# A change to a kernel

A Trainium2 kernel in Tile. Each change is traced through the code before it is run; then its result is given, and at the end why.

## The inputs

From the reference program:

~~~python
D_MODEL = 1024
BATCH = 1
SEQ = 128
DEPTH = 2
DEC_BATCH = 1
DEC_SEQ = 512
PAST_LEN = 128
GRID_W = 64
MLA_HEADS = 6
MLA_NOPE = 64
MLA_ROPE = 32
MLA_DV = 64
MLA_KV_RANK = 128
DIFF_HEADS = 6
DIFF_DH = 32
DIFF_DV = 2 * DIFF_DH
FOURIER_GROUPS = 4
FOURIER_GROUP_W = 64
FOURIER_WIDTH = FOURIER_GROUPS * FOURIER_GROUP_W
MIX_WIDTH = MLA_HEADS * MLA_DV + DIFF_HEADS * DIFF_DV + FOURIER_WIDTH
D_FF = 2816
CONV_W = 3
ROPE_BASE = 10000.0
Q_BLOCK = 128
EPS = 1e-6
MLA_SCALE = (MLA_NOPE + MLA_ROPE) ** -0.5
DIFF_SCALE = DIFF_DH ** -0.5
_MLA_Q_END = MLA_HEADS * (MLA_NOPE + MLA_ROPE)
_CKV_END = _MLA_Q_END + MLA_KV_RANK
_KROPE_END = _CKV_END + MLA_ROPE
_DQ_END = _KROPE_END + DIFF_HEADS * 2 * DIFF_DH
_DK_END = _DQ_END + DIFF_HEADS * 2 * DIFF_DH
_DV_END = _DK_END + DIFF_HEADS * DIFF_DV
IN_COLS = _DV_END + FOURIER_WIDTH
IN_SPLITS = (_MLA_Q_END, _CKV_END, _KROPE_END, _DQ_END, _DK_END, _DV_END)
kernel_name = "hybrid_mla_diffattn_fnet_prefix_dit_step"
~~~

The reference program's inputs, by name, type and shape:

~~~text
x_prompt: float32 [1, 128, 1024]
x_sample: float32 [1, 512, 1024]
c: float32 [1, 1024]
cache_mla_ckv: float32 [1, 2, 128, 128]
cache_mla_krope: float32 [1, 2, 128, 32]
cache_diff_k: float32 [1, 2, 128, 6, 64]
cache_diff_v: float32 [1, 2, 128, 6, 64]
c_ctx: float32 [1024]
w_ada: float32 [2, 1024, 6144]
b_ada: float32 [2, 6144]
g_mix_norm: float32 [2, 1024]
g_ffn_norm: float32 [2, 1024]
w_in: float32 [2, 1024, 2144]
g_kv_norm: float32 [2, 128]
w_uk: float32 [2, 128, 384]
w_uv: float32 [2, 128, 384]
lam_q1: float32 [2, 32]
lam_k1: float32 [2, 32]
lam_q2: float32 [2, 32]
lam_k2: float32 [2, 32]
g_diff_subln: float32 [2, 64]
w_out: float32 [2, 1024, 1024]
w_up: float32 [2, 1024, 5632]
w_conv: float32 [2, 3, 5632]
w_down: float32 [2, 2816, 1024]
g_final: float32 [1024]
~~~

## The kernel

This version passes the check below. Parts that the changes do not touch are left out, as marked.

~~~python
import itertools
import math
from contextlib import ExitStack, contextmanager
import numpy as np
import concourse.bass as bass
import concourse.tile as tile
from concourse import mybir
from concourse.masks import make_identity
from concourse._compat import with_exitstack
F32 = mybir.dt.float32
F32R = mybir.dt.float32r
BF16 = mybir.dt.bfloat16
AF = mybir.ActivationFunctionType
ALU = mybir.AluOpType
AX = mybir.AxisListType
DRAM = bass.MemoryType.DRAM
PSUM = bass.MemoryType.PSUM
P = 128
L = 2
D = 1024
NC_TOK = 128
NL_TOK = 512
TW = 642
LO = 130
HW = 646
NK = 8
NPAIR = 3
NFF = 22
EPS = 1e-6
MLA_SCALE = 96 ** -0.5
DIFF_SCALE = 32 ** -0.5
FGROUPS = ((0, 8), (8, 8), (16, 6))
KW = 768
QW = 512 + TW
BW = 512 + 128 + TW
@with_exitstack
def backbone_kernel(ctx: ExitStack, tc: tile.TileContext, A, O):
    nc = tc.nc
    gp = ctx.enter_context(tc.tile_pool(name="gp", bufs=1))
    dp = ctx.enter_context(tc.tile_pool(name="dp", bufs=1, space=DRAM))
    gps = ctx.enter_context(tc.tile_pool(name="gps", bufs=1, space=PSUM))
    def tpt(nm):
        return gps.tile([P, 512], F32, name=nm, tag="tp", bufs=2)
    def const(name, shape):
        t = gp.tile(shape, F32, name="c_" + name)
        nc.sync.dma_start(out=t, in_=A[name])
        return t
# ... lines 48 to 51 left out
    ident = gp.tile([P, P], F32, name="ident")
    make_identity(nc, ident)
    ones = gp.tile([P, 1], F32, name="ones")
    nc.vector.memset(ones, 1.0)
    onesr = gp.tile([1, P], F32, name="onesr")
    nc.vector.memset(onesr, 1.0)
    nhalf = gp.tile([P, 16], F32, name="nhalf")
    nc.vector.memset(nhalf, -0.5)
    mods = gp.tile([P, L, 48, 2], F32, name="mods")
    gain = gp.tile([P, L, 2, NK, 2], F32, name="gain")
    C = {}
    def late_consts(tmp):
# ... lines 64 to 69 left out
        lamt = tmp("lamt")[:, :L * 64].rearrange("p (l a d) -> p l a d", l=L, a=2)
        nc.vector.tensor_tensor(out=lamt, in0=lam[:, :, 0::2, :], in1=lam[:, :, 1::2, :], op=ALU.mult)
        lams = gp.tile([P, L, 2], F32, name="lams")
        nc.vector.tensor_reduce(out=lams, in_=lamt, axis=AX.X, op=ALU.add)
        nc.scalar.activation(out=lams, in_=lams, func=AF.Exp)
        neglam = gp.tile([P, L], F32, name="neglam")
        nc.vector.tensor_tensor(out=neglam, in0=lams[:, :, 1], in1=lams[:, :, 0], op=ALU.subtract)
        gs = gp.tile([P, L], F32, name="gs")
        for l in range(L):
            li = 0.8 - 0.6 * math.exp(-0.3 * l)
            nc.vector.tensor_scalar(out=neglam[:, l:l + 1], in0=neglam[:, l:l + 1], scalar1=-li, scalar2=None,
                                    op0=ALU.add)
            nc.vector.tensor_scalar(out=gs[:, l:l + 1], in0=C["g_sub"][:, l:l + 1], scalar1=1.0 - li, scalar2=None,
                                    op0=ALU.mult)
        C["neglam"], C["gs"] = neglam, gs
    @contextmanager
    def later(n):
        p = tc.cur_priority
        tc.cur_priority = p + n
        yield
        tc.cur_priority -= n
    def hi_lo(hi, lo, src, lo_eng=None):
        nc.scalar.copy(out=hi, in_=src)
        (lo_eng or nc.vector).tensor_tensor(out=lo, in0=src, in1=hi.bitcast(F32), op=ALU.subtract)
    def raw_tile(pool=None, bufs=2):
        return (pool or gp).tile([P, 1024], F32, name="raw", tag="raw", bufs=bufs)
    def weight(src, n, lo_eng=None, pool=None, bufs=2, rpool=None):
        raw = raw_tile(rpool, 2 if rpool is None else 1)
        nc.sync.dma_start(out=raw[:, :n], in_=src)
        hi = (pool or gp).tile([P, 1024], F32R, name="whi", tag="whi", bufs=bufs)
        lo = (pool or gp).tile([P, 1024], F32R, name="wlo", tag="wlo", bufs=bufs)
        hi_lo(hi[:, :n], lo[:, :n], raw[:, :n], lo_eng)
        return hi, lo
    def on(c):
        return nc.gpsimd if c == "P" else nc.vector
    def mm3(out, lh, ll, rh, rl, first, last):
        nc.tensor.matmul(out, lhsT=lh, rhs=rh, start=first, stop=False)
        nc.tensor.matmul(out, lhsT=lh, rhs=rl, start=False, stop=False)
        nc.tensor.matmul(out, lhsT=ll, rhs=rh, start=False, stop=last)
    def h_tiles(l, tag):
        hh = [gp.tile([P, HW], F32R, name=f"hh{k}_{tag}{l}", tag=f"hh{k}") for k in range(NK)]
        hl = [gp.tile([P, HW], F32R, name=f"hl{k}_{tag}{l}", tag=f"hl{k}") for k in range(NK)]
        return hh, hl
    def ada_cond(t):
        nc.sync.dma_start(out=t, in_=A["cond"].unsqueeze(0).to_broadcast([P, 2, D]))
        nc.scalar.activation(out=t, in_=t, func=AF.Silu)
        return t
    def ada_dve(l, j, wt, scond, junk):
        nc.sync.dma_start(out=wt, in_=A["w_adaT"][l, j])
        for c in range(2):
            nc.vector.tensor_tensor_reduce(
                out=junk, in0=wt, in1=scond[:, c], op0=ALU.mult, op1=ALU.add,
                scale=1.0, scalar=0.0, accum_out=mods[:, l, j, c:c + 1])
        nc.vector.tensor_scalar(out=mods[:, l, j], in0=mods[:, l, j], scalar1=bada[:, l, j:j + 1], scalar2=None,
                                op0=ALU.add)
    def ada_pool(l, j, wt, scond, prod):
        nc.sync.dma_start(out=wt, in_=A["w_adaT"][l, j])
        for c in range(2):
            nc.gpsimd.tensor_tensor(out=prod[:, c], in0=wt, in1=scond[:, c], op=ALU.mult)
            nc.scalar.activation(out=prod[:, c], in_=prod[:, c], func=AF.Copy, accum_out=mods[:, l, j, c:c + 1])
        nc.vector.tensor_scalar(out=mods[:, l, j], in0=mods[:, l, j], scalar1=bada[:, l, j:j + 1], scalar2=None,
                                op0=ALU.add)
    def ada_pe(j, wt, t):
        nc.sync.dma_start(out=wt, in_=A["w_ada0"][j])
        w = t[:, :2 * ADA_REP].rearrange("p (a c) -> p a c", c=2)
        for k in range(NK):
            nc.tensor.matmul(w, lhsT=wt[:, 128 * k:128 * k + 128],
                             rhs=scT[:, k].unsqueeze(1).to_broadcast([P, ADA_REP, 2]), start=k == 0, stop=k == NK - 1)
        nc.vector.tensor_scalar(out=mods[:, 0, j], in0=t[:, :2], scalar1=bada[:, 0, j:j + 1], scalar2=None, op0=ALU.add)
    def make_gain(l, n, k0=0, k1=NK):
        g = gmix if n == 0 else C["g_ffn"]
        for c in range(2):
            nc.vector.scalar_tensor_tensor(
                out=gain[:, l, n, k0:k1, c], in0=mods[:, l, 24 * n + 8 + k0:24 * n + 8 + k1, c], scalar=1.0,
                in1=g[:, l, k0:k1], op0=ALU.add, op1=ALU.mult)
    SEG = ((0, 128, 0), (LO, 512, 1))
    def rstd_bcast(sq, rhs, n, width, pool, eps=None, lat=None):
        pc, pl = tpt("rsc"), (lat or tpt)("rsl")
        for i in range(5):
            c0 = 0 if i == 0 else LO + 128 * (i - 1)
            nc.tensor.matmul(pc[:, 256 + n * i:256 + n * i + n], lhsT=sq[:, c0:c0 + 128], rhs=rhs, start=True, stop=True)
        ms = pool.tile([P, 10], F32, name="ms", tag="ms")
        if eps is None:
            nc.vector.tensor_scalar(out=ms[:, :5 * n], in0=pc[:, 256:256 + 5 * n], scalar1=1.0 / width, scalar2=EPS,
                                    op0=ALU.mult, op1=ALU.add)
        else:
            nc.vector.scalar_tensor_tensor(out=ms[:, :5 * n], in0=pc[:, 256:256 + 5 * n], scalar=1.0 / width, in1=eps,
                                           op0=ALU.mult, op1=ALU.add)
        rs = pool.tile([P, 10], F32, name="rs", tag="rs")
        nc.gpsimd.tensor_tensor(out=rs[:, :5 * n], in0=ms[:, :5 * n], in1=nhalf[:, :5 * n], op=ALU.pow)
        rb = pool.tile([P, 642], F32, name="rb", tag="t640")
        for i0, i1 in ((0, 1), (1, 5)):
            nc.vector.tensor_copy(
                rb[:, 128 * i0:128 * i1].rearrange("p (a b) -> p a b", b=128 // n),
                rs[:, n * i0:n * i1].unsqueeze(2).to_broadcast([P, n * (i1 - i0), 128 // n]))
            for i in range(i0, i1):
                o = pc[:, 0:128] if i == 0 else pl[:, 128 * (i - 1):128 * i]
                nc.tensor.matmul(o, lhsT=rb[:, 128 * i:128 * i + 128], rhs=ident, start=True, stop=True)
        return pc[:, 0:128], pl
    def sumsq(acc, xm, m, pool, o, w, eng=None):
        if m == 0:
            nc.scalar.activation(out=acc[:, o:o + w], in_=xm[:, o:o + w], func=AF.Square)
            return acc
        sq = pool.tile([P, 642], F32, name="sq", tag="t640")
        nc.scalar.activation(out=sq[:, o:o + w], in_=xm[:, o:o + w], func=AF.Square)
        if m < NK - 1:
            (eng or nc.gpsimd).tensor_tensor(out=acc[:, o:o + w], in0=acc[:, o:o + w], in1=sq[:, o:o + w], op=ALU.add)
        return sq
    def stats(hf, bd, sqs, pool):
        pc = tpt("rsh")
        toks = ((0, LO, bd - 128), (bd, bd + 128, TW - 128))[hf]
        for i, c0 in enumerate(toks):
            for n, q in enumerate(sqs):
                nc.tensor.matmul(pc[:, 400 + i:401 + i], lhsT=q[:, c0:c0 + 128], rhs=ones,
                                 start=n == 0, stop=n == len(sqs) - 1)
        ms = pool.tile([P, 10], F32, name="ms", tag="ms")
        nc.vector.tensor_scalar(out=ms[:, :3], in0=pc[:, 400:403], scalar1=1.0 / D, scalar2=EPS,
                                op0=ALU.mult, op1=ALU.add)
        rs = pool.tile([P, 10], F32, name="rs", tag="rs")
        nc.gpsimd.tensor_tensor(out=rs[:, :3], in0=ms[:, :3], in1=nhalf[:, :3], op=ALU.pow)
        rb = pool.tile([P, 642], F32, name="rb", tag="t640")
        nc.vector.tensor_copy(rb[:, :384].rearrange("p (a b) -> p a b", b=128),
                              rs[:, :3].unsqueeze(2).to_broadcast([P, 3, 128]))
        for i, n in enumerate((128, 128, bd - LO - 128 if hf == 0 else TW - bd - 256)):
            nc.tensor.matmul(pc[:, 128 * i:128 * i + n], lhsT=rb[:, 128 * i:128 * i + 128], rhs=ident[:, 128 - n:128],
                             start=True, stop=True)
        if hf == 0:
            return (0, 128, 0, pc[:, 0:128]), (LO, bd - LO, 1, pc[:, 128:128 + bd - LO])
        return ((bd, TW - bd, 1, pc[:, 0:TW - bd]),)
    def modulate(l, n, k, x, rb, hh, hl, pool, lo_pool=False):
        first = rb[0][0] == 0
        for t in (hh, hl):
            for z in ((0, 130) if first else (644,)):
                nc.gpsimd.memset(t[:, z:z + 2].bitcast(F32), 0.0)
        tt = pool.tile([P, 642], F32, name="nt", tag="t640")
        for o, w, c, r in rb:
            t = tt[:, o:o + w]
            nc.vector.scalar_tensor_tensor(out=t, in0=x[:, o:o + w], scalar=gain[:, l, n, k, c:c + 1],
                                           in1=r, op0=ALU.mult, op1=ALU.mult)
            sh = mods[:, l, 24 * n + k, c:c + 1]
            hi, lo = hh[:, o + 2:o + 2 + w], hl[:, o + 2:o + 2 + w]
            if lo_pool:
                nc.scalar.activation(out=t, in_=t, func=AF.Identity, bias=sh, scale=1.0)
                hi_lo(hi, lo, t, nc.gpsimd)
                continue
            nc.scalar.activation(out=hi, in_=t, func=AF.Identity, bias=sh, scale=1.0)
            nc.vector.scalar_tensor_tensor(out=lo, in0=t, scalar=sh, in1=hi.bitcast(F32),
                                           op0=ALU.add, op1=ALU.subtract)
    def attention(l, xs, rb, close_x):
        with tc.tile_pool(name=f"at{l}", bufs=1, side="left", reuse_waits="tile") as ap, \
                tc.tile_pool(name=f"ap{l}", bufs=1, space=PSUM, reuse_waits="tile") as pp:
            dk = [dp.tile([3, P, KW], F32, name=f"dk{p}_{l}") for p in range(NPAIR)]
            dq = [dp.tile([3, P, QW], F32, name=f"dq{p}_{l}") for p in range(NPAIR)]
            mq = dp.tile([6, P, 2, TW], F32, name=f"mq_{l}")
            mk = dp.tile([6, P, 2, KW], F32, name=f"mk_{l}")
            def t640(nm):
                return ap.tile([P, 642], F32, name=nm, tag="t640", bufs=T640_BUFS)
            def rtt(nm):
                return ap.tile([P, 642], F32, name=nm, tag="rt", bufs=RT_BUFS)
            def att(nm):
                return ap.tile([P, 642], F32, name=nm, tag="at", bufs=2)
            def avt(nm):
                return pp.tile([P, 512], F32, name=nm, tag="av", bufs=1)
            class Sm:
                def __init__(self, big):
                    self.big = big
                def tile(self, s, d, name, tag):
                    return self.big(name) if tag == "t640" else ap.tile(s, d, name=name, tag=tag, bufs=2)
            sm, sma = Sm(rtt), Sm(att)
            hh, hl = h_tiles(l, "n")
            def one(nm):
                return ap.tile([P, 2], F32, name=nm, tag=nm, bufs=8)
            def mmt(nm):
                return pp.tile([P, 512], F32, name=nm, tag="mm", bufs=1)
            def sct(nm):
                return pp.tile([P, 1024], F32, name=nm, tag="sc", bufs=2)
            def base():
                return ap.tile([P, 2, BW], F32R, name="base", tag="base", bufs=2)
            PH = ((2, 320), (322, 322))
            def proj(j, wide=False, mid=None, dst=None, scale=None):
                hi, lo = weight(A["w_in"][l, j], 1024, on(W_ENG[j]))
                ps = []
# ... lines 252 to 265 left out
                return ps
            def evac(dst, ps, scale=None, only=None):
                for i, ((o, w), s) in enumerate(zip(PH, ps)):
                    if only is not None and i != only:
                        continue
                    if scale is None:
                        nc.scalar.copy(out=dst[:, o - 2:o - 2 + w], in_=s)
                    else:
                        nc.scalar.activation(out=dst[:, o - 2:o - 2 + w], in_=s, func=AF.Copy, scale=scale)
# ... lines 275 to 288 left out
            def x32t():
                return ap.tile([P, BW], F32, name="x32", tag="x32", bufs=2)
# ... lines 291 to 303 left out
            def diff_q(p, wide=False, ps=None, mid=None):
                x = x32t()
                if ps:
                    evac(x[:, 512:512 + TW], ps, DIFF_SCALE)
                else:
                    proj(2 * p + 1, wide, mid, x[:, 512:512 + TW], DIFF_SCALE)
                rotate(x, 512 + LO, 2 * p + 1, p < PE_ROT)
                b = base()
                hi_lo(b[:, 0, :QW], b[:, 1, :QW], x[:, :QW], on(B_ENG[2 * p + 1]))
                nc.sync.dma_start(out=dq[p][1:3].rearrange("s d n -> d s n"), in_=b[:, :, :QW].bitcast(F32))
                nc.sync.dma_start(out=dq[p][0], in_=b[:, 0, :QW].bitcast(F32))
# ... lines 315 to 332 left out
                        def to(r, c):
                            return [(mq[0:4, r, s, c].rearrange("h d n -> d h n"), b[:, s])]
                    else:
                        def to(r, c):
                            return [(mq[4 + e, r, s, c], b[e::4, s]) for e in range(2)]
# ... lines 338 to 341 left out
            def mla_qnope(p, mid=None):
                x = rtt("qn")
                proj(9 + p, False, mid, x, MLA_SCALE)
                b = base()
                hi_lo(b[:, 0, :TW], b[:, 1, :TW], x, on(B_ENG[9 + p]))
                for e in range(2):
                    nc.sync.dma_start(out=mq[2 * p + e][0:64], in_=b[64 * e:64 * e + 64, :, :TW].bitcast(F32))
            def vvt(nm):
                return ap.tile([P, 6, 4, 64], F32R, name=nm, tag="VV", bufs=NPAIR)
            def v_split(vv, kt, src, eng=None):
                for i, t in enumerate(vv):
                    s = src[:, 128 * i:128 * i + 128].rearrange("p (e d) -> p e d", e=2)
                    hi, lo = t[:, kt, 0::3, :], t[:, kt, 1:3, :]
                    nc.scalar.copy(out=hi, in_=s)
                    (eng or nc.vector).tensor_tensor(out=lo, in0=s, in1=hi.bitcast(F32), op=ALU.subtract)
            def norm_first(before):
                get = lambda: [weight(A["w_in"][l, j], 1024) for j in range(2)]
                ws = get() if l else None
                ps = [sct("pk"), sct("pq")]
                for n in range(2 * NK):
                    hf, k = (n // NK, n % NK) if l else (n % 2, n // 2)
                    c0, w = PH[hf]
                    if l == 0 and hf == 0:
                        before(k)
                        ws = ws or get()
                    modulate(l, 0, k, xs[k], rb[hf], hh[k], hl[k], sm if l else Sm(t640), MOD_ENG[l][n] == "P")
                    s = slice(128 * k, 128 * k + 128)
                    r = slice(c0, c0 + w)
                    for (hi, lo), t in zip(ws, ps):
                        mm3(t[:, 512 * hf:512 * hf + w], hi[:, s], lo[:, s], hh[k][:, r], hl[k][:, r],
                            k == 0, k == NK - 1)
                return [[t[:, 512 * hf:512 * hf + w] for hf, (c0, w) in enumerate(PH)] for t in ps]
            def diff_v():
                vv = [vvt(f"VVd{p}") for p in range(NPAIR)]
                s0, s1, s2 = sct("vps0"), sct("vps1"), avt("vps2")
                ps = [s0[:, 0:384], s0[:, 512:896], s1[:, 0:384], s1[:, 512:896], s2[:, :384]]
                for i in range(4):
                    hi, lo = weight(A["w_v"][l, i], 768)
                    for t in range(5):
                        for k in (2 * i, 2 * i + 1):
                            c0 = 132 + 128 * t if t < 4 else 2
                            s = slice(c0, c0 + 128)
                            w = slice(384 * (k % 2), 384 * (k % 2) + 384)
                            mm3(ps[t], hh[k][:, s], hl[k][:, s], hi[:, w], lo[:, w], k == 0, k == NK - 1)
                        if i == 3 and t < 4:
                            v_split(vv, t, ps[t])
                vo = t640("vo")[:, :384]
                nc.scalar.copy(out=vo, in_=ps[4])
                v_split(vv, 5, vo, nc.gpsimd)
                nc.sync.dma_start(out=O["dv"][l], in_=vo)
                vc = t640("vc")[:, :384]
                nc.sync.dma_start(out=vc, in_=A["cache_dv"][l])
                v_split(vv, 4, vc, nc.gpsimd)
                return vv
            def soft(s_in, p_out, s_out):
                nm = one("nm")[:, 0:1]
                ax = AX.X if len(s_in.shape) == 2 else AX.XY
                nc.vector.tensor_reduce(out=nm, in_=s_in, axis=ax, op=ALU.max, negate=True)
                nc.scalar.activation(out=p_out, in_=s_in, func=AF.Exp, bias=nm, scale=1.0, accum_out=s_out)
            def combine(Ps, ss, w, qt):
                r = one("r")[:, 0:1]
                nc.vector.reciprocal(out=r, in_=ss[-1])
                if len(Ps) == 1:
                    on(N_ENG[qt]).tensor_scalar(out=Ps[0][:, :w], in0=Ps[0][:, :w], scalar1=r, scalar2=1.0,
                                            op0=ALU.mult, op1=ALU.mult)
                else:
                    c = one("c")[:, 0:1]
                    eng = nc.gpsimd if qt in COMB else nc.vector
                    eng.tensor_scalar(out=c, in0=r, scalar1=ss[0], scalar2=C["neglam"][:, l:l + 1],
                                      op0=ALU.mult, op1=ALU.mult)
                    if qt in COMB:
                        eng.tensor_scalar(out=Ps[1][:, :w], in0=Ps[1][:, :w], scalar1=c, scalar2=1.0,
                                          op0=ALU.mult, op1=ALU.mult)
                        eng.tensor_tensor(out=Ps[0][:, :w], in0=Ps[1][:, :w], in1=Ps[0][:, :w], op=ALU.add)
                    else:
                        eng.scalar_tensor_tensor(out=Ps[0][:, :w], in0=Ps[1][:, :w], scalar=c,
                                                 in1=Ps[0][:, :w], op0=ALU.mult, op1=ALU.add)
                return Ps[0]
            def attend(nmap, scores, vv, p, e, of, sums=None):
# ... lines 421 to 436 left out
                for half in range(2):
                    a = [block(2 * half), block(2 * half + 1)]
                    ac = block(4) if half == 1 else None
                    for b0 in (0, 2, 4):
# ... lines 441 to 449 left out
                        th = ap.tile([P, 512], F32R, name="th", tag="th", bufs=PT_BUFS)
                        tl = ap.tile([P, 512], F32R, name="tl", tag="tl", bufs=PT_BUFS)
# ... lines 452 to 468 left out
            def qtile():
                return xp[0].tile([P, 2 * QW], F32R, name="qs", tag="qs", bufs=2)
            def ktile():
                return ap.tile([P, 2 * KW], F32R, name="ks", tag="ks", bufs=2)
            def diff_head(p, e, of, sums):
                qs = qtile().rearrange("p (m n) -> p m n", m=2)
                ks = ktile().rearrange("p (m n) -> p m n", m=2)
                for t, d in ((ks, dk), (qs, dq)):
                    d = d[p].rearrange("s (d e m) n -> e (s d) m n", e=2, m=2)
                    nc.gpsimd.dma_start(out=t[0:96], in_=d[e])
                def scores(i, qt, sc):
                    if qt == 4:
                        nc.tensor.matmul(sc[:, :128], lhsT=qs[0:96, i, 512:640], rhs=ks[0:96, i, 640:768],
                                         start=True, stop=True)
                        return sc[:, :128], 128
                    nc.tensor.matmul(sc[:, 0:512], lhsT=qs[0:96, i, 128 * qt:128 * qt + 128],
                                     rhs=ks[0:96, i, 0:512], start=True, stop=True)
                    c0 = 512 + LO + 128 * qt
                    nc.tensor.matmul(sc[:, 512:640], lhsT=qs[0:96, i, c0:c0 + 128],
                                     rhs=ks[0:96, i, 512:640], start=True, stop=True)
                    return sc[:, :640], 640
                attend(2, scores, VV[p], p, e, of, sums)
            def oft():
                of = ap.tile([P, TW], F32, name="of", tag="of", bufs=OF_BUFS)
                nc.gpsimd.memset(of[:, 128:130], 0.0)
                return of
            def hd(c, e):
                return c[0], e, c[1], c[2]
            def diff_start(p):
                return oft(), ap.tile([P, 10], F32, name="sums", tag="sums", bufs=2)
            def diff_end(p, of, sums):
                sq = att("dsq")
                nc.scalar.activation(out=sq, in_=of, func=AF.Square)
                eps = ap.tile([P, 10], F32, name="eps", tag="eps", bufs=2)
                nc.vector.scalar_tensor_tensor(out=eps, in0=sums, scalar=EPS, in1=sums, op0=ALU.mult, op1=ALU.mult)
                rb = rstd_bcast(sq, C["sel"], 2, 64, sma, eps, avt)
                for o, w, c in SEG:
                    nc.vector.scalar_tensor_tensor(out=of[:, o:o + w], in0=of[:, o:o + w], scalar=C["gs"][:, l:l + 1],
                                                   in1=rb[c], op0=ALU.mult, op1=ALU.mult)
            def mla_ckv(wide=False):
                ckv = xp[0].tile([P, 2, KW], F32R, name="ckv")
# ... lines 510 to 561 left out
                def scores(i, qt, sc):
                    if qt == 4:
                        s = slice(0, 128)
                        mm3(sc[:, :128], q[:, 0, s], q[:, 1, s], k[:, 0, 640:768], k[:, 1, 640:768], True, True)
                        return sc[:, :128], 128
                    s = slice(LO + 128 * qt, LO + 128 * qt + 128)
                    for hf in range(2):
                        c = slice(320 * hf, 320 * hf + 320)
                        mm3(sc[:, 512 * hf:512 * hf + 320], q[:, 0, s], q[:, 1, s],
                            k[:, 0, c], k[:, 1, c], True, True)
                    return sc.rearrange("p (a b) -> p a b", a=2)[:, :, :320], 640
                attend(1, scores, vv, p, e, of)
            def put(p, of, oh, ol):
                hi_lo(oh[p][:, 2:2 + TW], ol[p][:, 2:2 + TW], of, on(O_ENG[p]))
            def fourier_u(mid):
                u = ap.tile([P, 2, 2, 642], F32R, name="uT", tag="base", bufs=2)
# ... lines 578 to 589 left out
            def fourier(u, oh, ol):
                ta = ap.tile([P, 2, 512], F32R, name="ta", tag="x32", bufs=2)
                nc.gpsimd.dma_start(out=ta, in_=A["dft_a"])
                tb = ap.tile([P, 2, 1282], F32R, name="tb", tag="base", bufs=2)
# ... lines 594 to 597 left out
                def ypair(n):
                    return (ap.tile([P, 642], F32R, name="yh", tag="rt", bufs=RT_BUFS)[:, :n],
                            ap.tile([P, 642], F32R, name="yl", tag="rt", bufs=RT_BUFS)[:, :n])
                def left(g, c):
                    return u[:, 0, g, c], u[:, 1, g, c]
# ... lines 603 to 616 left out
                rh = ap.tile([1, 256], F32R, name="rowh")
                rl = ap.tile([1, 256], F32R, name="rowl")
# ... lines 619 to 651 left out
            if l == 0:
                scond = ap.tile([P, 2, BW], F32, name="scond", tag="base", bufs=2)[:, :, :D]
                crow = ap.tile([1, 2 * BW], F32, name="crow", tag="base", bufs=2)[:, :2 * D]
# ... lines 655 to 662 left out
                junk = ap.tile([P, 2 * 642], BF16, name="junk0", tag="t640", bufs=T640_BUFS)[:, :D]
                prod = ap.tile([P, 2, BW], F32, name="prod", tag="base", bufs=2)[:, :, :D]
                slots = iter((("VV", 6 * 256, NPAIR), ("ks", 2 * KW, 2), ("x32", BW, 2), ("VV", 6 * 256, NPAIR),
                              ("ks", 2 * KW, 2), ("x32", BW, 2), ("VV", 6 * 256, NPAIR)) * 3)
                def before(k):
                    for j, eng in zip((k, 8 + k), ADA_ENG[k]):
                        tag, n, b = next(slots)
                        t = ap.tile([P, n], F32, name="ada0", tag=tag, bufs=b)[:, :D]
                        if eng == "P":
                            ada_pe(j, t, (avt if j % 2 else mmt)("adaps"))
                        elif eng == "V":
                            ada_dve(0, j, t, scond, junk)
                        else:
                            ada_pool(0, j, t, scond, prod)
                    make_gain(0, 0, k, k + 1)
            pk, pq = norm_first(before)
            close_x()
            xp = [tc.tile_pool(name=f"ax{l}", bufs=1, side="right", reuse_waits="tile")]
# ... lines 681 to 686 left out
            VV = diff_v()
            gates = list(range(16, 24)) if l == 0 else []
            def gate(n):
                for _ in range(min(n, len(gates))):
                    w, t = raw_tile(), mmt("ada2p")
                    with later(FILL):
                        ada_pe(gates.pop(0), w, t)
            z = x32t()
            nc.gpsimd.memset(z, 0.0)
            for s in range(2):
                for r, c in ((slice(64, 96), slice(512, KW)), (slice(96, 128), slice(0, 512))):
                    nc.sync.dma_start(out=mk[:, r, s, c].rearrange("h d n -> d h n"),
                                      in_=z[0:32, 0:c.stop - c.start].unsqueeze(1).to_broadcast([32, 6, c.stop - c.start]))
            diff_k(1, True)
            mla_ckv(True)
            vv, of, c, g, ws = [], {}, {}, None, []
            job = {"q": diff_q, "k": diff_k, "n": mla_qnope}
            for t in SEQ[l].split():
                a, p = t[0], int(t[1]) if len(t) > 1 and t[1].isdigit() else 0
                m = g if t[-1] == "+" else None
                if a == "d":
                    if t[2] == "0":
                        c[p] = diff_start(p)
                    diff_head(p, int(t[2]), *c[p])
                elif a == "m":
                    if t[2] == "0":
                        of[p] = oft()
                    mla_head(p, int(t[2]), vv[p], of[p])
# ... lines 715 to 736 left out
                elif a == "w":
                    ws.append(weight(A["w_out"][l, p], 1024, on(WO_ENG[l][p])))
            xg.__exit__(None, None, None)
            return oh, ol, ws
    xspill = dp.tile([NK, P, TW], F32, name="xspill")
    def residual(x, ps, o, w, gate):
        nc.vector.scalar_tensor_tensor(out=x[:, o:o + w], in0=ps, scalar=gate, in1=x[:, o:o + w],
                                       op0=ALU.mult, op1=ALU.add)
    def x_pool(nm):
        g = tc.tile_pool(name=nm, bufs=1, side="right", reuse_waits="tile")
        p = g.__enter__()
        xs = [p.tile([P, TW], F32, name=f"x{m}_{nm}") for m in range(NK)]
        acc = lambda: p.tile([P, TW], F32, name="acc_" + nm, tag="acc")
        return xs, acc, lambda: g.__exit__(None, None, None)
    def first():
        xs, accs, close = x_pool("xin")
        class Pl:
            n = 0
            def tile(self, s, d, name, tag):
                if tag != "t640":
                    return gp.tile(s, d, name=name, tag=tag, bufs=2)
                self.n += 1
                return gp.tile([P, HW], d, name=f"{name}{self.n}", tag=f"hl{7 - self.n % 6}")
        pl = Pl()
        acc = accs()
# ... lines 762 to 764 left out
        rb = [stats(hf, 321, [acc, sq], pl) for hf in range(2)]
        return xs, rb, close
    def ffn(l, oh, ol, ws):
        xs, accs, close = x_pool(f"x{l}")
        with tc.tile_pool(name=f"ff{l}", bufs=1, side="left", reuse_waits="tile") as fp, \
                tc.tile_pool(name=f"fps{l}", bufs=1, space=PSUM, reuse_waits="tile") as pf, ExitStack() as fpx:
            class Pl:
                def tile(self, s, d, name, tag):
                    return fp.tile(s, d, name=name, tag=name, bufs=FB.get(name, 2))
            pool = Pl()
            turn = itertools.count()
            def weight3(src, n):
                p = fp if next(turn) % 3 == 2 else None
                return weight(src, n, None, p, 1 if p else 2, p)
            wconv = fp.tile([P, NFF, 2, 3], F32, name="wconv")
            nc.sync.dma_start(out=wconv, in_=A["w_conv"][:, l])
            def pst(nm):
                return pf.tile([P, 512], F32, name=nm, tag="f", bufs=6)
            def ada_list(js, xpool=None, engs=""):
                scond = ada_cond(fp.tile([P, 2, D], F32, name="scond", tag="scond"))
                junk = fp.tile([P, D], BF16, name="junk", tag="junk")
                if "P" in engs:
                    prod = xpool.tile([P, 2, D], F32, name="prod", tag="prod")
                def step(n):
                    for _ in range(min(n, len(js))):
                        ll, j = js.pop(0)
                        wt = (xpool if xpool and j % 2 else fp).tile([P, D], F32, name="ada", tag="ada", bufs=ADA_BUFS)
                        if engs[j - 24:j - 23] == "P":
                            ada_pool(ll, j, wt, scond, prod)
                        else:
                            ada_dve(ll, j, wt, scond, junk)
                return step
            def load_x(m0, m1):
                for m in range(m0, m1):
                    nc.sync.dma_start(out=xs[m], in_=A["xT"][m] if l == 0 else xspill[m])
            load_x(0, XL)
            acc = accs()
            with tc.tile_pool(name=f"wo{l}", bufs=1, side="left", reuse_waits="tile") as wop:
                ws, rb = list(ws), []
                step = lambda n: None
                if l == 0:
                    step = ada_list([(l, j) for j in range(24, 40)], wop, ADA2_ENG)
                step(ADA2_STEP[0])
                for hf, (c0, w) in enumerate(((0, 322), (322, 320))):
                    for m in range(NK):
                        if hf == 0:
                            if m > 1:
                                ws.append(weight(A["w_out"][l, m], 1024, on(WO_ENG[l][m]), wop, NK - 2, fp if m % 3 == RAWX else None))
                            load_x(max(m, XL), m + 1)
                        t = pst("wo")[:, :w]
                        r = slice(2 + c0, 2 + c0 + w)
                        for k in (3, 4, 5, 6, 7, 0, 1, 2):
                            s = slice(128 * k, 128 * k + 128)
                            mm3(t, ws[m][0][:, s], ws[m][1][:, s], oh[k][:, r], ol[k][:, r], k == 3, k == 2)
                        gt = mods[:, l, 16 + m]
                        if hf == 0:
                            residual(xs[m], t[:, 0:128], 0, 128, gt[:, 0:1])
                            residual(xs[m], t[:, LO:322], LO, 192, gt[:, 1:2])
                        else:
                            residual(xs[m], t, 322, 320, gt[:, 1:2])
                        sq = sumsq(acc, xs[m], m, pool, c0, w)
                        if hf == 0:
                            step(ADA2_STEP[m + 1])
                    rb.append(stats(hf, 322, [acc, sq], pool))
                    step(16)
                    if hf == 0:
                        make_gain(l, 1)
                    for k in range(NK):
                        modulate(l, 1, k, xs[k], rb[hf], oh[k], ol[k], pool, MOD2_ENG[l][8 * hf + k] == "P")
                hh, hl = oh, ol
            gpl = fpx.enter_context(tc.tile_pool(name=f"fg{l}", bufs=1, side="left", reuse_waits="tile"))
            step = lambda n: None
            if l + 1 < L:
                step = ada_list([(l, j) for j in range(40, 48)] + [(l + 1, j) for j in range(48)])
            acc = accs()
            for f0, nf in FGROUPS:
                G = []
                for j in range(f0, f0 + nf):
                    c = []
                    for gv in range(2):
                        wh, wl = weight3(A["w_up"][l, j, gv], 1024)
                        ct = gpl.tile([P, 2, 322], F32, name="cg" if gv == 0 else "cv", tag=f"c{gv}", bufs=2)
                        cw = wconv[:, j, gv]
                        for hf in range(2):
                            t = pst("up")[:, :324]
                            r = slice(322 * hf, 322 * hf + 324)
                            for k in range(NK):
                                s = slice(128 * k, 128 * k + 128)
                                mm3(t, wh[:, s], wl[:, s], hh[k][:, r], hl[k][:, r], k == 0, k == NK - 1)
                            d = ct[:, hf]
                            nc.scalar.activation(out=d, in_=t[:, 1:323], func=AF.Copy, scale=cw[:, 1:2])
                            nc.vector.scalar_tensor_tensor(out=d, in0=t[:, 0:322], scalar=cw[:, 0:1], in1=d,
                                                           op0=ALU.mult, op1=ALU.add)
                            nc.vector.scalar_tensor_tensor(out=d, in0=t[:, 2:324], scalar=cw[:, 2:3], in1=d,
                                                           op0=ALU.mult, op1=ALU.add)
                        c.append(ct)
                    nc.scalar.activation(out=c[0], in_=c[0], func=AF.Silu)
                    nc.gpsimd.tensor_tensor(out=c[0], in0=c[0], in1=c[1], op=ALU.mult)
                    gh = gpl.tile([P, 2, 322], F32R, name="gh", tag="gh", bufs=GV_BUFS)
                    gl = gpl.tile([P, 2, 322], F32R, name="gl", tag="gl", bufs=GV_BUFS)
                    hi_lo(gh, gl, c[0], nc.gpsimd)
                    G.append((gh, gl))
                    step(3)
                if f0 + nf == NFF:
                    step(48)
                    if l + 1 < L:
                        make_gain(l + 1, 0)
                last = f0 + nf == NFF
                for hs in ((0,), (1,)) if last else ((0, 1),):
                    for m in range(NK):
                        wh, wl = weight3(A["w_down"][l, m, :, 128 * f0:128 * (f0 + nf)], 128 * nf)
                        gt = mods[:, l, 40 + m]
                        for hf in hs:
                            t = pst("dn")[:, :322]
                            for j in range(nf):
                                s = slice(128 * j, 128 * j + 128)
                                mm3(t, wh[:, s], wl[:, s], G[j][0][:, hf], G[j][1][:, hf], j == 0, j == nf - 1)
                            if hf == 0:
                                residual(xs[m], t[:, 1:129], 0, 128, gt[:, 0:1])
                                residual(xs[m], t[:, 131:322], LO, 191, gt[:, 1:2])
                            else:
                                residual(xs[m], t[:, 0:321], 321, 321, gt[:, 1:2])
                            if last:
                                sq = sumsq(acc, xs[m], m, pool, 321 * hf, 321)
                        if l + 1 < L and hs == (1,):
                            nc.sync.dma_start(out=xspill[m], in_=xs[m])
                    if last:
                        rb[hs[0]] = stats(hs[0], 321, [acc, sq], pool)
                        if l + 1 == L:
                            for k in range(NK):
                                y = pool.tile([P, 642], F32, name="y", tag="t640")
                                for o, w, c, r in rb[hs[0]]:
                                    nc.vector.scalar_tensor_tensor(out=y[:, o:o + w], in0=xs[k][:, o:o + w],
                                                                   scalar=C["g_fin"][:, k:k + 1], in1=r,
                                                                   op0=ALU.mult, op1=ALU.mult)
                                    dst = O["yc"][k] if c == 0 else O["yl"][k][:, o - LO:o - LO + w]
                                    nc.sync.dma_start(out=dst, in_=y[:, o:o + w])
            if l + 1 < L:
                return xs, rb, close
        close()
    x = first()
    for l in range(L):
        x = ffn(l, *attention(l, *x))
MOD_ENG = ('VVPPVPVVPVVVVPVV', 'VVVVVVVVVVVVVVVV')
MOD2_ENG = ('PPPPPPPPPPVVPVPV', 'VPVVVVVVVVPVVVPV')
WO_ENG = ("VVVVVVVV", "VVVVVVVV")
FILL = 5000
ADA_REP = 64
ADA_BUFS = 2
ADA2_ENG = "VPVPVPVPVPVPVPVP"
RAWX = 1
XL = 2
ADA2_STEP = (0, 0, 0, 2, 2, 3, 3, 3, 3)
COMB = (1,)
W_ENG = 'VVPPPPPPVPPPPPPVP'
B_ENG = 'PPPPPPPPPPPPVPVPV'
R_ENG = 'PVPPPPPPP'
O_ENG = 'PPPPPVVP'
N_ENG = 'PPPPP'
SEQ = ('q1 d00 d01 k2 q2 K0 B+ . g d10 A+ e0 . d11 g g n0 e1 g d20 K1 n1+ d21 . g n2+ g g . K2 U+ . g g m00 . e2 m01 P m10 F p0 m11 p1 m20 w0 w1 m21 p2', 'd00 q1 d01 k2 q2 K0 d10 g B+ . g g A+ e0 . K1 g d11 e1 n0 g n1+ d20 . n2+ . g K2 g . d21 U+ m00 . g g e2 P m01 m10 F m11 p0 m20 w0 w1 m21 p2 p1')
PE_ROT = 1
ADA_ENG = ('VG', 'GP', 'GV', 'GP', 'VV', 'PP', 'GV', 'PG')
T640_BUFS = 6
RT_BUFS = 2
FB = {"sq": 2, "nt": 3, "rb": 2, "y": 3}
PT_BUFS = 3
OF_BUFS = 4
GV_BUFS = 10
def _split12(x):
    b = np.ascontiguousarray(x, np.float32).view(np.uint32).astype(np.uint64)
    b = (b + 0x7FF + ((b >> 12) & 1)) & 0xFFFFF000
    hi = b.astype(np.uint32).view(np.float32)
    return hi, (x - hi).astype(np.float32)
# ... lines 938 to 953 left out
    def dft(n):
        a = 2.0 * np.pi * ((np.arange(n)[:, None] * np.arange(n)[None, :]) % n) / n
        return np.cos(a), np.sin(a)
# ... lines 957 to 974 left out
_ROT = np.arange(P).reshape(4, 2, 2, 8).transpose(2, 1, 3, 0).reshape(P)
_ROT32 = np.arange(32).reshape(2, 2, 8).transpose(1, 0, 2).reshape(32)
def _layout(i):
# ... lines 978 to 993 left out
    o["g_sub"] = np.tile(a["g_diff_subln"], (1, 2)).T
# ... lines 995 to 1021 left out
_OUT = {"yc": (NK, P, 128), "yl": (NK, P, 512), "ckv": (L, P, 128), "kr": (L, 32, 128),
        "dk": (L, NPAIR, P, 128), "dv": (L, 128, 384)}
def _unlayout(r):
    T = lambda v: np.ascontiguousarray(v)
    return (T(r["yc"].reshape(D, 128).T[None]),
            T(r["yl"].reshape(D, 512).T[None]),
            T(r["ckv"].transpose(0, 2, 1)[None]),
            T(r["kr"][:, np.argsort(_ROT32)].transpose(0, 2, 1)[None]),
            T(r["dk"][:, :, np.argsort(_ROT)].reshape(L, 384, 128).transpose(0, 2, 1).reshape(1, L, 128, 6, 64)),
            T(r["dv"].reshape(1, L, 128, 6, 64)))
def kernel(**inputs):
    import concourse.bacc as _bacc
    from concourse.bass_utils import run_bass_kernel_spmd as _run
    nc = _bacc.Bacc("TRN2", target_bir_lowering=False, num_devices=1)
    arrays = {f"in_{k}": v for k, v in _layout(inputs).items()}
    ins = {k[3:]: nc.dram_tensor(k, v.shape, mybir.dt.from_np(v.dtype), kind="ExternalInput").ap()
           for k, v in arrays.items()}
    outs = {k: nc.dram_tensor(f"out_{k}", s, F32, kind="ExternalOutput").ap() for k, s in _OUT.items()}
    with tile.TileContext(nc, schedule_with_timeline_sim=True) as tc:
        backbone_kernel(tc, ins, outs)
    r = _run(nc, [arrays], core_ids=[0])
    return _unlayout({k: np.asarray(r.results[0][f"out_{k}"]) for k in _OUT})
~~~

## The check

Each version is built for the chip and then run in the instruction-level simulator with its race detector on. The run must end, and the outputs must be finite and agree with the reference within bounds. A version can fail by a data race, a semaphore race, a deadlock, NaN or inf, wrong values, a read of memory that it has not written, or a refusal by the build. The simulator fills memory that was never written with NaN and refuses most reads of bytes that still belong to an earlier tile. Tile gives a tile its slot at its first write; tiles of one tag take their slots in the order in which the code first writes them, while other ready work may be reordered; a deadlock over slots is found when the kernel is built.

## Change 1, to the kernel above

~~~diff
--- before.py
+++ after.py
@@ -106,6 +106,10 @@
         nc.tensor.matmul(out, lhsT=lh, rhs=rh, start=first, stop=False)
         nc.tensor.matmul(out, lhsT=lh, rhs=rl, start=False, stop=False)
         nc.tensor.matmul(out, lhsT=ll, rhs=rh, start=False, stop=last)
+    def warm(n, lhsT, rhs):
+        t = tpt("warm")[:, :rhs.shape[-1]]
+        for _ in range(n):
+            nc.tensor.matmul(t, lhsT=lhsT, rhs=rhs, start=True, stop=True)
     def h_tiles(l, tag):
         hh = [gp.tile([P, HW], F32R, name=f"hh{k}_{tag}{l}", tag=f"hh{k}") for k in range(NK)]
         hl = [gp.tile([P, HW], F32R, name=f"hl{k}_{tag}{l}", tag=f"hl{k}") for k in range(NK)]
@@ -175,13 +179,16 @@
         if m < NK - 1:
             (eng or nc.gpsimd).tensor_tensor(out=acc[:, o:o + w], in0=acc[:, o:o + w], in1=sq[:, o:o + w], op=ALU.add)
         return sq
-    def stats(hf, bd, sqs, pool):
+    def stats(hf, bd, sqs, pool, nwarm=0):
         pc = tpt("rsh")
         toks = ((0, LO, bd - 128), (bd, bd + 128, TW - 128))[hf]
         for i, c0 in enumerate(toks):
             for n, q in enumerate(sqs):
                 nc.tensor.matmul(pc[:, 400 + i:401 + i], lhsT=q[:, c0:c0 + 128], rhs=ones,
                                  start=n == 0, stop=n == len(sqs) - 1)
+        if nwarm:
+            q = sqs[-1][:, toks[0]:toks[0] + 128]
+            warm(nwarm, q, q)
         ms = pool.tile([P, 10], F32, name="ms", tag="ms")
         nc.vector.tensor_scalar(out=ms[:, :3], in0=pc[:, 400:403], scalar1=1.0 / D, scalar2=EPS,
                                 op0=ALU.mult, op1=ALU.add)
@@ -375,7 +382,10 @@
                 vv = [vvt(f"VVd{p}") for p in range(NPAIR)]
                 s0, s1, s2 = sct("vps0"), sct("vps1"), avt("vps2")
                 ps = [s0[:, 0:384], s0[:, 512:896], s1[:, 0:384], s1[:, 512:896], s2[:, :384]]
+                lo = None
                 for i in range(4):
+                    if i > 1:
+                        warm(7, lo[:, :128], lo[:, :512])
                     hi, lo = weight(A["w_v"][l, i], 768)
                     for t in range(5):
                         for k in (2 * i, 2 * i + 1):
@@ -705,6 +715,8 @@
                 a, p = t[0], int(t[1]) if len(t) > 1 and t[1].isdigit() else 0
                 m = g if t[-1] == "+" else None
                 if a == "d":
+                    if t == "d00":
+                        warm(7, hh[NK - 1][:, 2:130], hh[NK - 1][:, 130:642])
                     if t[2] == "0":
                         c[p] = diff_start(p)
                     diff_head(p, int(t[2]), *c[p])
@@ -811,6 +823,8 @@
                             if m > 1:
                                 ws.append(weight(A["w_out"][l, m], 1024, on(WO_ENG[l][m]), wop, NK - 2, fp if m % 3 == RAWX else None))
                             load_x(max(m, XL), m + 1)
+                        if l == 0 and hf == 0 and m > 0:
+                            warm(5, ws[m - 1][1][:, :128], ws[m - 1][1][:, :512])
                         t = pst("wo")[:, :w]
                         r = slice(2 + c0, 2 + c0 + w)
                         for k in (3, 4, 5, 6, 7, 0, 1, 2):
@@ -825,7 +839,7 @@
                         sq = sumsq(acc, xs[m], m, pool, c0, w)
                         if hf == 0:
                             step(ADA2_STEP[m + 1])
-                    rb.append(stats(hf, 322, [acc, sq], pool))
+                    rb.append(stats(hf, 322, [acc, sq], pool, 8 if hf or l == 0 else 0))
                     step(16)
                     if hf == 0:
                         make_gain(l, 1)
@@ -837,38 +851,32 @@
             if l + 1 < L:
                 step = ada_list([(l, j) for j in range(40, 48)] + [(l + 1, j) for j in range(48)])
             acc = accs()
-            for f0, nf in FGROUPS:
-                G = []
-                for j in range(f0, f0 + nf):
-                    c = []
-                    for gv in range(2):
-                        wh, wl = weight3(A["w_up"][l, j, gv], 1024)
-                        ct = gpl.tile([P, 2, 322], F32, name="cg" if gv == 0 else "cv", tag=f"c{gv}", bufs=2)
-                        cw = wconv[:, j, gv]
-                        for hf in range(2):
-                            t = pst("up")[:, :324]
-                            r = slice(322 * hf, 322 * hf + 324)
-                            for k in range(NK):
-                                s = slice(128 * k, 128 * k + 128)
-                                mm3(t, wh[:, s], wl[:, s], hh[k][:, r], hl[k][:, r], k == 0, k == NK - 1)
-                            d = ct[:, hf]
-                            nc.scalar.activation(out=d, in_=t[:, 1:323], func=AF.Copy, scale=cw[:, 1:2])
-                            nc.vector.scalar_tensor_tensor(out=d, in0=t[:, 0:322], scalar=cw[:, 0:1], in1=d,
-                                                           op0=ALU.mult, op1=ALU.add)
-                            nc.vector.scalar_tensor_tensor(out=d, in0=t[:, 2:324], scalar=cw[:, 2:3], in1=d,
-                                                           op0=ALU.mult, op1=ALU.add)
-                        c.append(ct)
-                    nc.scalar.activation(out=c[0], in_=c[0], func=AF.Silu)
-                    nc.gpsimd.tensor_tensor(out=c[0], in0=c[0], in1=c[1], op=ALU.mult)
-                    gh = gpl.tile([P, 2, 322], F32R, name="gh", tag="gh", bufs=GV_BUFS)
-                    gl = gpl.tile([P, 2, 322], F32R, name="gl", tag="gl", bufs=GV_BUFS)
-                    hi_lo(gh, gl, c[0], nc.gpsimd)
-                    G.append((gh, gl))
-                    step(3)
-                if f0 + nf == NFF:
-                    step(48)
-                    if l + 1 < L:
-                        make_gain(l + 1, 0)
+            def up(j):
+                c = []
+                for gv in range(2):
+                    wh, wl = weight3(A["w_up"][l, j, gv], 1024)
+                    ct = gpl.tile([P, 2, 322], F32, name="cg" if gv == 0 else "cv", tag=f"c{gv}", bufs=2)
+                    cw = wconv[:, j, gv]
+                    for hf in range(2):
+                        t = pst("up")[:, :324]
+                        r = slice(322 * hf, 322 * hf + 324)
+                        for k in range(NK):
+                            s = slice(128 * k, 128 * k + 128)
+                            mm3(t, wh[:, s], wl[:, s], hh[k][:, r], hl[k][:, r], k == 0, k == NK - 1)
+                        d = ct[:, hf]
+                        nc.scalar.activation(out=d, in_=t[:, 1:323], func=AF.Copy, scale=cw[:, 1:2])
+                        nc.vector.scalar_tensor_tensor(out=d, in0=t[:, 0:322], scalar=cw[:, 0:1], in1=d,
+                                                       op0=ALU.mult, op1=ALU.add)
+                        nc.vector.scalar_tensor_tensor(out=d, in0=t[:, 2:324], scalar=cw[:, 2:3], in1=d,
+                                                       op0=ALU.mult, op1=ALU.add)
+                    c.append(ct)
+                nc.scalar.activation(out=c[0], in_=c[0], func=AF.Silu)
+                nc.gpsimd.tensor_tensor(out=c[0], in0=c[0], in1=c[1], op=ALU.mult)
+                gh = gpl.tile([P, 2, 322], F32R, name="gh", tag="gh", bufs=GV_BUFS)
+                gl = gpl.tile([P, 2, 322], F32R, name="gl", tag="gl", bufs=GV_BUFS)
+                hi_lo(gh, gl, c[0], nc.gpsimd)
+                return gh, gl
+            def down(f0, nf, G):
                 last = f0 + nf == NFF
                 for hs in ((0,), (1,)) if last else ((0, 1),):
                     for m in range(NK):
@@ -889,7 +897,7 @@
                         if l + 1 < L and hs == (1,):
                             nc.sync.dma_start(out=xspill[m], in_=xs[m])
                     if last:
-                        rb[hs[0]] = stats(hs[0], 321, [acc, sq], pool)
+                        rb[hs[0]] = stats(hs[0], 321, [acc, sq], pool, 8 if hs == (1,) and l + 1 < L else 0)
                         if l + 1 == L:
                             for k in range(NK):
                                 y = pool.tile([P, 642], F32, name="y", tag="t640")
@@ -899,6 +907,17 @@
                                                                    op0=ALU.mult, op1=ALU.mult)
                                     dst = O["yc"][k] if c == 0 else O["yl"][k][:, o - LO:o - LO + w]
                                     nc.sync.dma_start(out=dst, in_=y[:, o:o + w])
+            G = {}
+            for f0, nf in FGROUPS:
+                for j in range(f0, f0 + nf):
+                    G[j] = up(j)
+                    step(3)
+                    if j == f0 and f0:
+                        down(f0 - 8, 8, [G.pop(i) for i in range(f0 - 8, f0)])
+            step(48)
+            if l + 1 < L:
+                make_gain(l + 1, 0)
+            down(f0, nf, [G[i] for i in range(f0, NFF)])
             if l + 1 < L:
                 return xs, rb, close
         close()
~~~

### Trace

1. The hunks in order.
- New `warm`: takes a PSUM tile of tag `tp` (pool `gps`, `bufs=2`, one bank each) and issues `n` matmuls, each `start=True, stop=True`. Nothing reads the result.
- `stats` gains `nwarm`: `warm(nwarm, q, q)` stands after the sum matmuls into `pc`, before `ms`.
- `diff_v`: for i = 2, 3, warm on the previous `lo` (tag `wlo`, `bufs=2`).
- At token `d00`: warm on `hh[7][:, 2:130]` and `hh[7][:, 130:642]`.
- Output projection: l = 0, hf = 0, m = 1..7, warm on `ws[m - 1][1]`.
- First `stats` call in `ffn`: `nwarm` 8 when hf = 1 or l = 0.
- The FFN body is split into `up(j)` and `down(f0, nf, G)`; tags `c0`, `c1`, `gh`, `gl`, `f`, `whi`, `wlo`, `raw`.
- Second `stats` call: `nwarm` 8 for hs = (1,), l = 0.
- New driver loop: `down` of a group follows the first `up` of the next group.

2. Are the operands of `warm` legal? Outputs are `[:, :128]` or `[:, :512]` fp32, at most one bank, on 128 partitions, which matches the 128 columns of each `lhsT`. Both operands lie in SBUF with 128 partitions and share a dtype: F32 for `q`, F32R for `lo`, `hh` and `ws`. The Trainium skill, page "PSUM — Partial Sum Buffer", states that a first matmul clears the written-bits of its own bank only. Tile pads a PSUM tile to a bank, so `warm` never sits in the bank of a live group. In `diff_v` the groups `ps[t]` stay open from i = 0 to i = 3, but in tags `sc` and `av`, so their bits are untouched. No new PSUM tag appears, so the bank total is unchanged.

3. Can the two `tp` slots lock in the first `stats` call of `ffn`? `stats` holds `pc` and the returned `rb` views point into it. Layer 0, hf = 0: `rsh` takes slot A, `warm` takes slot B. At entry the earlier holders are attention tiles and `wo` warm tiles, whose accessors all come earlier in the code. `warm` has only its own eight matmuls as accessors and frees B. `modulate(l, 1, k, ..., rb[hf], ...)` for k = 0..7 runs inside the same hf trip and is the last reader of A. At hf = 1 `rsh` takes a free slot and `warm` takes the other, which waits at most for the hf = 0 modulates. Those need nothing from hf = 1. Layer 1: at hf = 0 `nwarm` is 0, and at hf = 1 the picture is that of layer 0. No cycle arises here.

4. The second `stats` call, in `down` with `last` true. For hs = (0,): `rb[0] = stats(0, 321, ..., 0)`, and `pc` takes slot A. For l = 1 the loop `if l + 1 == L` reads it at once, and `nwarm` is 0 for both halves. For l = 0 no line of `ffn` reads `rb[0]`; it leaves through `return xs, rb, close`. For hs = (1,), l = 0: `pc = tpt("rsh")` is first written by the sum matmuls and takes slot B. Next `warm(8, q, q)` asks for a third `tp` tile. B is still to be read by `ms` and by the next layer. A is read only by `modulate(l, 0, k, xs[k], rb[hf], ...)` in `norm_first` of layer 1. With `(n // NK, n % NK) if l`, trips n = 0..7 read `rb[0]`. So `warm` gets a slot only after trip n = 7 has read A.

5. Does trip n = 7 depend on `warm`? Slots are given at first write, and other ready work may be reordered, so the eight matmuls can be placed later unless a dependency forbids it.
- `ms`, `rs`, `rb` and the broadcast matmuls depend on `pc`, not on the `warm` tile.
- `warm` reads `q = sqs[-1][:, 321:449]`, where `sqs[-1]` is the `sq` tile of m = 7, from `pool.tile`, which is `fp.tile(...)`. The pool `fp` is `ff0`, opened `side="left", reuse_waits="tile"`. That `sq` tile is released only after `warm` has run.
- After `ff0` closes, `attention(1, ...)` opens `at1`, also `side="left"`, over the space that `ff0` gave up. A tile of `at1` placed on the bytes of that `sq` slot waits for its release.
- `modulate` at layer 1 uses `sm if l`, so its scratch `tt` is `rtt`, tag `rt` in `ap`, two slots. Its other operands are in `gp` (`hh`, `hl`, `gain`, `mods`), in the right pool (`xs`) and in `gps` (`rb[hf]`).
The cycle would be: `warm` waits for A, A waits for `modulate` n = 0..7, `modulate` waits for an `rt` slot, and the `rt` slot waits for the `sq` slot or for the closing of `ff0`.

6. Do the bytes overlap? One `sq` or `rt` tile is 642 × 4 = 2568 bytes. In `ff0`, `wconv` and `acc`-side tiles come first, and the tags `whi`, `wlo`, `raw`, `scond`, `junk`, `ada`, `ms`, `rs`, `sq`, `nt`, `rb` share the rest. The order of addresses inside a pool is not given by the printed lines. Read by its name, the wait is per overlapping tile. With eight trips over two `rt` slots, one free slot is enough to advance, so both slots would have to lie on that one `sq` slot. `at1` spans many tens of KiB, so the overlap is possible but unlikely. On TensorE the `warm` matmuls land between the `mm3` groups into `sct` tiles, in another bank. At hf = 1 no `tp` tile is requested before `rb[1]` is read, in the printed lines.

7. Are the bytes read by `warm` written? `sumsq` writes `sq[:, o:o + w]`.
- Output projection: hf = 0 writes 0:322 and `q` is 0:128; hf = 1 writes 322:642 and `q` is 322:450.
- `down`, hf = 1: it writes 321:642 and `q` is 321:449.
- `diff_v`: `hi_lo` writes `lo[:, :768]` and 0:512 is read. The read comes before the next `weight`, with one other slot free.
- `hh[7]`: `modulate` writes 2:130, zeroes 130:132, writes 132:323 (o = 130, w = 191), then 323:644. All of 2:642 is covered before `d00`.
- `ws[m - 1][1]`: 1024 columns are written, by `w0`, `w1` or the `ws.append` of the previous trip.

8. The driver loop by hand. j = 0..7 fills G; `j == f0 and f0` is false for f0 = 0. At j = 8, nine `gh` tiles are live against `GV_BUFS = 10`, then `down(0, 8, G[0..7])` runs with `last` false. At j = 16, G[8..16] is nine tiles, then `down(8, 8)`: 16 ≠ 22. After the loop f0 = 16, nf = 6, so `down(16, 6, G[16..21])` has `last` true. Each weight slice matches its G list, and `mm3` consumes every weight before the next of its tag.

9. Are the gates ready? `down` reads `mods[:, l, 40 + m]`. For l = 0, `step(3)` pops j = 40..47 within the first three trips, long before j = 8. The list has 56 entries and 22 × 3 = 66 pops empty it. For l = 1 they come from that same list. `up` reads `hh`, `hl` and never `xs`, so moving `down` later changes no value. The names `sq`, `rb` and `acc` resolve inside `down`: `sq` is set under `if last` before use.

10. Weighing. No fault is certain on the printed lines. The riskiest new access is `warm` in `stats(1, 321, ...)` at layer 0, a third `tp` tile beside `rb[0]` and `rb[1]`. It is closed by the layer 1 `modulate` reads of `rb[0]`, which depend on no result of `warm`. A slot deadlock at build time remains possible through the held `sq` tile. The forecast is a pass, with deadlock the next most likely outcome.

Verdict before the run: it passes the check (chance of passing: 57 in 100).

### Result

The version deadlocked.

~~~text
DeadlockException: Deadlock detected!
Tile hh0_o1_12718 (needed by I-14011, InstMemset from kernel.py::210) is waiting for a slot of tag 'hh0' of pool 'gp' (bufs=1); all of that tag's slots are held by hh0_n1_9853.
Tile hl0_o1_12726 (needed by I-14013, InstMemset from kernel.py::210) is waiting for a slot of tag 'hl0' of pool 'gp' (bufs=1); all of that tag's slots are held by hl0_n1_9861.
Tile hh1_o1_12719 (needed by I-14022, InstMemset from kernel.py::210) is waiting for a slot of tag 'hh1' of pool 'gp' (bufs=1); all of that tag's slots are held by hh1_n1_9854.
Tile hl1_o1_12727 (needed by I-14024, InstMemset from kernel.py::210) is waiting for a slot of tag 'hl1' of pool 'gp' (bufs=1); all of that tag's slots are held by hl1_n1_9862.
Tile hh2_o1_12720 (needed by I-14035, InstMemset from kernel.py::210) is waiting for a slot of tag 'hh2' of pool 'gp' (bufs=1); all of that tag's slots are held by hh2_n1_9855.
Tile hl2_o1_12728 (needed by I-14037, InstMemset from kernel.py::210) is waiting for a slot of tag 'hl2' of pool 'gp' (bufs=1); all of that tag's slots are held by hl2_n1_9863.
Tile hh3_o1_12721 (needed by I-14046, InstMemset from kernel.py::210) is waiting for a slot of tag 'hh3' of pool 'gp' (bufs=1); all of that tag's slots are held by hh3_n1_9856.
Tile hl3_o1_12729 (needed by I-14048, InstMemset from kernel.py::210) is waiting for a slot of tag 'hl3' of pool 'gp' (bufs=1); all of that tag's slots are held by hl3_n1_9864.
Tile hh4_o1_12722 (needed by I-14057, InstMemset from kernel.py::210) is waiting for a slot of tag 'hh4' of pool 'gp' (bufs=1); all of that tag's slots are held by hh4_n1_9857.
Tile hl4_o1_12730 (needed by I-14059, InstMemset from kernel.py::210) is waiting for a slot of tag 'hl4' of pool 'gp' (bufs=1); all of that tag's slots are held by hl4_n1_9865.
Tile hh5_o1_12723 (needed by I-14068, InstMemset from kernel.py::210) is waiting for a slot of tag 'hh5' of pool 'gp' (bufs=1); all of that tag's slots are held by hh5_n1_9858.
[cut]
~~~

## Trying a fix

Steps 4 and 5 describe the likely cycle: `warm` in layer 0's last `stats` wants a third `tp` slot. The cut message shows `hh0_n1_9853` and its layer 1 peers held, so `hh0_o1_12718` waits. A repair can give that `warm` a slot released without layer 1.

~~~diff
--- before.py
+++ after.py
@@ -107,6 +107,6 @@
         nc.tensor.matmul(out, lhsT=lh, rhs=rl, start=False, stop=False)
         nc.tensor.matmul(out, lhsT=ll, rhs=rh, start=False, stop=last)
-    def warm(n, lhsT, rhs):
-        t = tpt("warm")[:, :rhs.shape[-1]]
+    def warm(n, lhsT, rhs, wt=tpt):
+        t = wt("warm")[:, :rhs.shape[-1]]
         for _ in range(n):
             nc.tensor.matmul(t, lhsT=lhsT, rhs=rhs, start=True, stop=True)
@@ -180,5 +180,5 @@
             (eng or nc.gpsimd).tensor_tensor(out=acc[:, o:o + w], in0=acc[:, o:o + w], in1=sq[:, o:o + w], op=ALU.add)
         return sq
-    def stats(hf, bd, sqs, pool, nwarm=0):
+    def stats(hf, bd, sqs, pool, nwarm=0, wt=tpt):
         pc = tpt("rsh")
         toks = ((0, LO, bd - 128), (bd, bd + 128, TW - 128))[hf]
@@ -189,5 +189,5 @@
         if nwarm:
             q = sqs[-1][:, toks[0]:toks[0] + 128]
-            warm(nwarm, q, q)
+            warm(nwarm, q, q, wt)
         ms = pool.tile([P, 10], F32, name="ms", tag="ms")
         nc.vector.tensor_scalar(out=ms[:, :3], in0=pc[:, 400:403], scalar1=1.0 / D, scalar2=EPS,
@@ -840,5 +840,5 @@
                         if hf == 0:
                             step(ADA2_STEP[m + 1])
-                    rb.append(stats(hf, 322, [acc, sq], pool, 8 if hf or l == 0 else 0))
+                    rb.append(stats(hf, 322, [acc, sq], pool, 8 if hf or l == 0 else 0, pst))
                     step(16)
                     if hf == 0:
@@ -898,5 +898,5 @@
                             nc.sync.dma_start(out=xspill[m], in_=xs[m])
                     if last:
-                        rb[hs[0]] = stats(hs[0], 321, [acc, sq], pool, 8 if hs == (1,) and l + 1 < L else 0)
+                        rb[hs[0]] = stats(hs[0], 321, [acc, sq], pool, 8 if hs == (1,) and l + 1 < L else 0, pst)
                         if l + 1 == L:
                             for k in range(NK):
~~~

Both `ffn` calls of `stats` now warm in tag `f`, whose six slots are freed by residuals or convolution reads already issued. `rb[0]` and `rb[1]` keep the two `tp` slots, and `sq` is released without layer 1. No bank is added. Layer 1's PSUM pool may wait for the short warm tile, which needs nothing later. The remaining risk is a separate cycle through the attention warms, since the message is cut; a pass is more likely. Chance of passing: 77 in 100.

The patched version passed the check.

The run confirms that moving the warms of the two `ffn` calls of `stats` to tag `f` removes the deadlock; the patched version was not run on a chip. All the added warm matmuls remain, so the patch cures the fault and gives up none of them. It does not show which pool edge closed the cycle, and the hunk at `stats(hf, 322, ...)` was not tested alone. The message speaks against a need for that hunk: `hh0_n1_9853` holds its slot, so every use of layer 0's `hh0` tile was over, and `hh3_o1_12721`, the first that the output projection reads, had no slot, so layer 1's output projection had not begun. The stall lies between the two, in layer 1's attention.

## Why change 1 failed

The rule comes from the check and the code: tiles of one tag are first written in code order, and a slot comes free only after the last use of its tile. Before the change two `rsh` tiles crossed from layer 0 to layer 1, exactly what `bufs=2` holds, and no third `tp` tile stood behind them in `ffn`. The last `sq` was read only by the sum matmuls into `pc`, which had its slot, so no tile of `ff0` waited on layer 1. With the change, the warm tile is the third, it waits for layer 1's reads of `rb[0]`, and its matmuls hold that `sq` meanwhile. The `hh` and `hl` lines of the message are the consequence: the `n1` tiles are not released while layer 1's attention stands still, so the memsets of the `o1` tiles wait. The edge from that held `sq` to the scratch of `at1` remains likely, since no message names it.

On a chip. The build stops while the instructions are being ordered, so no program exists and nothing reaches a chip.

The trace in hindsight. Step 5 wrote out the cycle, and step 6 dismissed it: "the overlap is possible but unlikely". It judged by the bytes of one `sq` slot and by "one free slot is enough to advance", while granting that the order of addresses inside a pool was not given by the printed lines. Step 10 kept deadlock as the second most likely outcome, yet called the access closed by reads that "depend on no result of `warm`". That tests data dependence, while the cycle runs through slots and pool space.

The printed code showed a third tile on a two-slot tag whose holder `rb[0]` is last read only after `ff0` closes, and the matmuls that write that third tile read from `ff0`. The reads of `rb[0]` also need scratch in `at1`, which opens on the side that `ff0` gave up. No line broke this chain, so deadlock should have ranked first.

Step 6 also placed "`acc`-side tiles" in `ff0`; `acc` comes from the right-side `x_pool`. The counts of step 8 hold.

To carry over. When an added instruction takes a tile from a shared tag, count the live tiles of that tag against `bufs` and find each holder's last use. If the new instruction must wait for such a use, ask what it keeps unreleased while it waits. There is a cycle if that use itself needs a slot or space so held, for instance in a pool opened later over the same bytes. Where the placement is not known, count the cycle as a leading risk and not as a certainty.
